# A change to a kernel

A Trainium2 kernel in Tile. Each change is traced through the code before it is run; then its result is given, and at the end why.

## The inputs

From the reference program:

~~~python
D_MODEL = 1024
BATCH = 1
SEQ = 2048
DEPTH = 2
N_MIXERS = 2
N_LRU = (DEPTH + 1) // 2
N_RET = DEPTH // 2
D_RNN = 3 * D_MODEL // 2
N_GATE_BLOCKS = 16
BLOCK_W = D_RNN // N_GATE_BLOCKS
CONV_W = 4
C_RG = 8.0
RET_HEADS = D_MODEL // 256
QK_HEAD = 256
V_HEAD = 2 * QK_HEAD
QK_DIM = RET_HEADS * QK_HEAD
V_DIM = RET_HEADS * V_HEAD
CHUNK = 128
ROPE_BASE = 10000.0
RMS_EPS = 1e-6
GN_EPS = 1e-5
kernel_name = "hybrid_rglru_retention_sandwich"
_drawn_inputs = setup_inputs
def setup_inputs(seed: int = 0) -> dict:
    key = jax.random.key(seed)
    ks = jax.random.split(key, 16)
    f32 = jnp.float32
    def nrm(k, shape, fan_in):
        return jax.random.normal(k, shape, f32) * (fan_in ** -0.5)
    x = jax.random.normal(ks[0], (BATCH, SEQ, D_MODEL), f32)
    norm_pre = 1.0 + 0.05 * jax.random.normal(ks[1], (DEPTH, D_MODEL), f32)
    norm_post = 1.0 + 0.05 * jax.random.normal(ks[2], (DEPTH, D_MODEL), f32)
    lru_w_in = nrm(ks[3], (N_LRU, D_MODEL, 2 * D_RNN), D_MODEL)
    lru_conv_w = nrm(ks[4], (N_LRU, CONV_W, D_RNN), CONV_W)
    lru_conv_b = 0.02 * jax.random.normal(ks[5], (N_LRU, D_RNN), f32)
    lru_w_a = nrm(ks[6], (N_LRU, N_GATE_BLOCKS, BLOCK_W, BLOCK_W), BLOCK_W)
    lru_b_a = 0.02 * jax.random.normal(ks[7], (N_LRU, D_RNN), f32)
    lru_w_x = nrm(ks[8], (N_LRU, N_GATE_BLOCKS, BLOCK_W, BLOCK_W), BLOCK_W)
    lru_b_x = 0.02 * jax.random.normal(ks[9], (N_LRU, D_RNN), f32)
    a_c = jax.random.uniform(ks[10], (N_LRU, D_RNN), f32, minval=0.9, maxval=0.999)
    sig = a_c ** (1.0 / C_RG)
    lru_lambda = jnp.log(sig) - jnp.log1p(-sig)
    lru_w_out = nrm(ks[11], (N_LRU, D_RNN, D_MODEL), D_RNN)
    ret_w_in = nrm(ks[12], (N_RET, D_MODEL, 2 * QK_DIM + 2 * V_DIM), D_MODEL)
    ret_w_out = nrm(ks[13], (N_RET, V_DIM, D_MODEL), V_DIM)
    return {"x": x, "norm_pre": norm_pre, "norm_post": norm_post,
            "lru_w_in": lru_w_in, "lru_conv_w": lru_conv_w, "lru_conv_b": lru_conv_b,
            "lru_w_a": lru_w_a, "lru_b_a": lru_b_a, "lru_w_x": lru_w_x, "lru_b_x": lru_b_x,
            "lru_lambda": lru_lambda, "lru_w_out": lru_w_out,
            "ret_w_in": ret_w_in, "ret_w_out": ret_w_out}
def setup_inputs(seed=0):
    import zlib
    import numpy as np
    out = dict(_drawn_inputs(seed))
    spreads = {}
    factors = {'lru_b_a': 8.0, 'lru_b_x': 7.764}
    for name, (base, spread) in spreads.items():
        noise = np.random.default_rng([zlib.crc32(name.encode()), seed]).standard_normal(out[name].shape)
        drawn = base * np.exp(spread * noise) if base else spread * noise
        out[name] = __import__('jax').numpy.asarray(drawn.astype(out[name].dtype))
    for name, factor in factors.items():
        out[name] = (out[name] * factor).astype(out[name].dtype)
    return out
~~~

## The kernel

This version passes the check below. Parts that the changes do not touch are left out, as marked.

~~~python
import math
from contextlib import ExitStack
import concourse.bass as bass
import concourse.tile as tile
from concourse import mybir
from concourse.masks import make_identity
F32 = mybir.dt.float32
F32R = mybir.dt.float32r
I32 = mybir.dt.int32
AF = mybir.ActivationFunctionType
ALU = mybir.AluOpType
PSUM = bass.MemoryType.PSUM
P = 128
T = 2048
D = 1024
KC = D // P
DR = 1536
NCH = DR // P
NG = 4
TB = 512
NB = T // TB
CW = 4
NH = 4
VH = 512
C = 128
BR = 256
NBR = T // BR
CPB = BR // C
RMS_EPS = 1e-6
# ... lines 30 to 32 left out
class Pool:
    def __init__(self, k, name, tags, side="left"):
        self.ctx = k.tc.tile_pool(name=name, bufs=1, side=side, reuse_waits="tile")
        self.pool = self.ctx.__enter__()
        self.k = k
        self.bufs = {t: b for t, _, _, b in tags}
        self.ready = {t: self.pool.tile(list(sh), dt, tag=t, name=k.uid(t), bufs=b) for t, sh, dt, b in tags}
    def close(self):
        self.ctx.__exit__(None, None, None)
    def tile(self, tag, shape, dt=F32):
        n = 1
        for d in shape[1:]:
            n *= d
        t = self.ready.pop(tag, None)
        if t is None or t.dtype != dt:
            t = self.pool.tile([P, n], dt, tag=tag, name=self.k.uid(tag), bufs=self.bufs[tag])
        v = t[: shape[0], :n]
        if len(shape) > 2:
            names = "abcd"[: len(shape) - 1]
# ... lines 52 to 60 stand in the diff
        self.const = ctx.enter_context(tc.tile_pool(name="const", bufs=1))
        self.wpool = Pool(self, "wpool", (("pad", (P, 24), F32, 1), ("wraw", (P, 1024), F32, 2), ("w", (P, 1024), F32R, 16)))
        self.weights, self.wraw = list(weights), []
        self.ident = self.const.tile([P, P], F32, tag="ident", name="ident")
        make_identity(nc, self.ident)
        self.ones = self.const.tile([P, P], F32, tag="ones", name="ones")
        nc.vector.memset(self.ones, 1.0)
    def uid(self, s):
        self.n += 1
        return f"{s}_{self.n}"
    def pe(self, ins):
        if self.lastpe is not None:
            self.tc.add_manual_dep(ins.ins, self.lastpe.name,
                                   mybir.DependencyInfo(mybir.DependencyClass.NoSync, mybir.DependencyReason.DATA),
                                   reason="order")
        self.lastpe = ins.ins
    def mm(self, out, lhsT, rhs, start, stop):
        self.pe(self.nc.tensor.matmul(out, lhsT, rhs, start=start, stop=stop))
    def transpose(self, out, src):
        self.pe(self.nc.tensor.transpose(out, src, self.ident))
    def load(self, dst, src):
        self.tc.keep_in_program_order(self.nc.sync.dma_start(dst, src))
    def tiny(self, s, n=1, bufs=4):
        return self.const.tile([P, n], F32, tag=f"{s}{n}", name=self.uid(s), bufs=bufs)
    def bank(self, shape, s="ps"):
        n = 1
        for d in shape[1:]:
            n *= d
        t = self.ps.tile([P, 512], F32, tag="ps", name=self.uid(s))
        v = t[: shape[0], :n]
        if len(shape) == 3:
            v = v.rearrange("p (a b) -> p a b", b=shape[2])
        return v
    def kept(self, ins, keep=True):
        if keep:
            self.tc.keep_in_program_order(ins)
    def split(self, hi, lo, raw, keep=False):
        self.kept(self.nc.scalar.activation(hi, raw, AF.Copy), keep)
        self.kept(self.nc.vector.tensor_tensor(lo, raw, hi.bitcast(F32), ALU.subtract), keep)
    def fetch(self, n, pool=None, tag="wraw"):
        while len(self.wraw) < n and self.weights:
            raw = (pool or self.wpool).tile(tag, (P, 1024))
            self.load(raw, self.weights.pop(0))
            self.wraw.append(raw)
    def weight(self, pool=None, tag="w", shape=(P, 1024), keep=True, ahead=2, tiles=None):
        self.fetch(1)
        pool = pool or self.wpool
        hi, lo = tiles or [pool.tile(tag, (P, 1024), F32R) for _ in range(2)]
        self.split(hi, lo, self.wraw.pop(0), keep)
        self.fetch(ahead)
# ... lines 111 to 118 stand in the diff
        for k in range(3):
            if n == 1:
                v.scalar_tensor_tensor(t, y, y, zh, ALU.mult, ALU.mult)
            else:
                v.tensor_tensor(t, y, y, ALU.mult)
                v.tensor_tensor(t, t, zh, ALU.mult)
            v.scalar_tensor_tensor(out if k == 2 else y, t, 1.5, y, ALU.add, ALU.mult)
    def decay_coeffs(self, lam, scratch):
        nc = self.nc
        buf = scratch.tile("c", (P, TB))
        tl = {}
        def t(s, dt=F32):
            tl[s] = buf[:, len(tl) * 16 : len(tl) * 16 + NCH]
            return tl[s] if dt == F32 else tl[s].bitcast(dt)
        ts, tt, stt = nc.vector.tensor_scalar, nc.vector.tensor_tensor, nc.vector.scalar_tensor_tensor
        z, n, r, p = t("z"), t("n"), t("r"), t("p")
# ... lines 135 to 137 left out
        ts(n, z, 1.4426950408889634, magic, ALU.mult, ALU.add)
        ts(n, n, magic, None, ALU.subtract)
        ln2hi = 0.693359375
        ln2lo = math.log(2.0) - ln2hi
        stt(r, n, ln2hi, z, ALU.mult, ALU.subtract)
        stt(r, n, ln2lo, r, ALU.mult, ALU.add)
        ts(p, r, 1.0 / 40320.0, None, ALU.mult)
        for c in (5040.0, 720.0, 120.0, 24.0, 6.0, 2.0, 1.0):
            stt(p, p, 1.0 / c, r, ALU.add, ALU.mult)
        ts(p, p, 1.0, None, ALU.add)
        w = t("w", I32)
        ts(w, n, -8388608.0, 127.0 * 8388608.0, ALU.mult, ALU.add)
        e = t("e")
        tt(e, p, w.bitcast(F32), ALU.mult)
        d = t("d")
        ts(d, e, 2.0, None, ALU.add)
        nc.vector.reciprocal(d, d)
        s, q = t("s"), t("q")
        tt(s, e, d, ALU.mult)
        tt(q, s, s, ALU.mult)
        u = t("u")
        ts(u, q, 1.0 / 19.0, None, ALU.mult)
        for c in (17.0, 15.0, 13.0, 11.0, 9.0, 7.0, 5.0, 3.0):
            stt(u, u, 1.0 / c, q, ALU.add, ALU.mult)
        stt(u, u, 1.0, s, ALU.add, ALU.mult)
        m = t("m")
        ts(m, lam, -1.0, 0.0, ALU.mult, ALU.max)
        stt(u, u, 2.0, m, ALU.mult, ALU.add)
        kt = self.const.tile([P, NCH], F32, tag="kt", name="kt")
        ke = self.const.tile([P, NCH], F32, tag="ke", name="ke")
        ts(kt, u, 4.0, None, ALU.mult)
        ts(ke, u, -8.0, None, ALU.mult)
        return kt, ke
    def small(self, src, s, queue=None):
        t = self.const.tile(list(src.shape), F32, tag=s, name="c_" + s)
# ... lines 173 to 179 stand in the diff
                                           ("u", (P, TB + CW - 1), F32, 3)))
        px = self.px = Pool(self, "p1x", (("xp", (P, 4 * TB), F32R, 4), ("xr", (P, 1024), F32, 2), ("pad", (P, 24), F32, 1)), "right")
        self.halo, self.last = [None] * 3, [None] * 3
        steps = [(g, b) for g in range(NG) for b in range(NB)]
        self.xsrc = [xT[b, j] for b in range(NB) for j in range(4)]
        self.xraw, self.xnext = [], [(g, b, j) for g, b in steps for j in range(4)]
        self.xs = [[self.tc.dram_tile([P, 4 * TB], F32, name=f"xs_{b}_{j}") for j in range(4)] for b in range(NB)]
        self.gain = self.small(gain, "gain0")
        cw, cb, lam, ba, bx = (self.small(a, t, nc.gpsimd) for a, t in
                               ((conv_w, "cw"), (conv_b, "cb"), (lam, "lam"), (b_a, "ba"), (b_x, "bx")))
        def gates(g):
# ... lines 191 to 219 stand in the diff
            us = self.rglru_u(b, mm, sc[b])
# ... lines 221 to 279 stand in the diff
        if g > 0:
            self.load(both.bitcast(F32), self.xs[b][j])
            return hi, lo
        self.fetch_x(1)
        raw = self.xraw.pop(0)
# ... lines 285 to 311 stand in the diff
        out = [self.bank([P, TB], "mm") for _ in tiles]
        order = [(k, i) for k in range(KC) for i in range(3)]
# ... lines 314 to 338 stand in the diff
        order = [(k, i) for i in range(2) for k in ks] if halves else [(k, i) for k in ks for i in range(2)]
        for k, i in order:
            for n, (a, c) in enumerate(PASSES):
                self.mm(o[i], piece(k, c), w[k][a][:, 512 * i : 512 * i + 512],
                        start=(k == 0 and n == 0), stop=(k == K - 1 and n == 2))
    def post_norm(self, res, o, gpost, xres, dst, keep=False):
        nc = self.nc
        sq = self.tiny("psq", 2, 2)
        for i in range(2):
            self.kept(nc.scalar.activation(res[:, 512 * i : 512 * i + 512], o[i], AF.Square, accum_out=sq[:, i : i + 1]), keep)
        z, rs = self.tiny("pz"), self.tiny("prs")
        self.kept(nc.vector.tensor_tensor(z, sq[:, 0:1], sq[:, 1:2], ALU.add), keep)
        nc.vector.tensor_scalar(z, z, 1.0 / D, RMS_EPS, ALU.mult, ALU.add)
        self.rsqrt(rs, z)
        for i in range(2):
            sl = slice(512 * i, 512 * i + 512)
            nc.vector.scalar_tensor_tensor(res[:, sl], o[i], rs, gpost[:, sl], ALU.mult, ALU.mult)
            nc.vector.tensor_tensor(res[:, sl], res[:, sl], xres[:, sl], ALU.add)
        nc.gpsimd.dma_start(dst, res)
    def last_norm(self, res, junk, o, gpost, xres, dst):
        nc = self.nc
        sq = self.tiny("psq", 2, 2)
        halves = [slice(0, 512), slice(512, 1024)]
        for i, sl in enumerate(halves):
            nc.scalar.activation(junk[:, sl], o[i], AF.Square, accum_out=sq[:, i : i + 1])
            nc.vector.tensor_tensor(res[:, sl], o[i], gpost[:, sl], ALU.mult)
        z, rs = self.tiny("pz"), self.tiny("prs")
        nc.vector.tensor_tensor(z, sq[:, 0:1], sq[:, 1:2], ALU.add)
        nc.vector.tensor_scalar(z, z, 1.0 / D, RMS_EPS, ALU.mult, ALU.add)
        self.rsqrt(rs, z)
        for sl, queue in zip(halves, (nc.sync, nc.scalar)):
            nc.vector.scalar_tensor_tensor(res[:, sl], res[:, sl], rs, xres[:, sl], ALU.mult, ALU.add)
            queue.dma_start(dst[:, sl], res[:, sl])
    def rows(self, t, src):
        self.load(t, src.partition_broadcast(P))
        return t
    def fetch_y(self, n):
        while len(self.yraw) < n and self.ysrc:
            src, c, t = self.ysrc.pop(0)
# ... lines 378 to 387 stand in the diff
        nc = self.nc
        pending, o, done = [], {}, {}
        def piece(t):
            pcs, s = self.pcs[t // 2], t % 2
            return lambda k, c: pcs[k // 4][c][:, k % 4, s * P : s * P + P]
        def upto(t, k):
            if t not in o:
                o[t] = [self.bank([P, 512], "o") for _ in range(2)]
            self.product(o[t], w, piece(t), range(done.get(t, 0), k), NCH)
# ... lines 397 to 405 stand in the diff
        upto(3, 4)
        self.p1.close()
        m = self.common = Pool(self, "common", tuple((f"m{i}", (P, 1024), F32, n) for i, n in enumerate((2, 2, 2, 2, 1, 3))))
        pw = Pool(self, "p2w", (("pad", (P, 1024), F32, 1), ("w2", (P, 1024), F32R, 8)))
        gpost, gpre = self.rows(m.tile("m4", (P, D)), gpost), self.rows(m.tile("m5", (P, D)), gpre)
        w2 = [pw.tile("w2", (P, 1024), F32R) for _ in range(8)]
        w += [self.weight(keep=False, tiles=w2[i : i + 2]) for i in (0, 2, 4, 6)]
        for q in range(NBR):
            for s in range(2):
                t, t0 = 2 * q + s, q * 256 + s * P
                xr = m.tile("m0", (P, D))
                self.load(xr, x[t0 : t0 + P, :])
                upto(t, NCH)
                if q + 1 == NBR and s == 1:
                    pw.close()
                    self.py.close()
                    then = self.retention_start(h1T, *begin)
                for _ in range((0, 0, 1, 1, 2)[t] if t < 5 else 1):
                    self.to_channels(*pending.pop(0), keep=t + 1 == 2 * NBR)
                if t == 13:
                    self.fetch(4, m, "m5")
                if s == 1:
                    if q == 0:
                        self.pcs[1] += [self.y_piece() for _ in range(2)]
                    elif q + 1 < NBR:
                        self.pcs.append([self.y_piece() for _ in range(3)])
                if t + 1 == 2 * NBR:
                    then[1].w += [self.first_weight(i) for i in range(4, 6)]
                res = m.tile("m1", (P, D))
                self.post_norm(res, o.pop(t), gpost, xr, x1[q][s], t + 1 == 2 * NBR)
                h = m.tile("m2", (P, D))
                sq, z, rs = self.tiny("nsq"), self.tiny("nz"), self.tiny("nrs")
                nc.scalar.activation(h, res, AF.Square, accum_out=sq)
                nc.vector.tensor_scalar(z, sq, 1.0 / D, RMS_EPS, ALU.mult, ALU.add)
                self.rsqrt(rs, z)
                nc.vector.scalar_tensor_tensor(h, res, rs, gpre, ALU.mult, ALU.mult)
                pending.append((h, h1T[q][:, :, s * P : s * P + P]))
        return then, pending[0]
    def to_channels(self, h, dst, keep=False):
        ht = self.common.tile("m3", (P, KC, P))
        for i in range(2):
# ... lines 447 to 450 left out
            self.kept(self.nc.scalar.activation(ht[:, 4 * i : 4 * i + 4, :], tp, AF.Copy), keep)
        self.nc.gpsimd.dma_start(dst, ht)
    def head_weight(self, i, ahead=2):
        args = () if i < 8 else (self.p3, "w3")
        return self.weight(*args, shape=(P, 2, 512) if i >= 4 else (P, KC, P), ahead=ahead)
    def first_weight(self, i):
        w = self.head_weight(i, 2 if i > 7 else 0)
        if i < 6:
            self.fetch(4, *((self.common, "m5") if i in (2, 3) else ()))
        return w
    def retention_start(self, h1T, cos, sin, mask, dec):
        self.p3 = Pool(self, "p3", (("hp", (P, 2 * BR), F32R, 8), ("w3", (P, 1024), F32R, 8)))
        self.p3r = Pool(self, "p3r", (("rotB", (P, 2 * BR), F32, 1), ("rotA", (P, 2 * BR), F32, 2),
                                      ("qp", (P, 1024), F32R, 2), ("kp", (P, 2 * BR), F32R, 4), ("mask", (P, C), F32, 1),
                                      ("cos", (P, BR), F32, 2), ("sin", (P, BR), F32, 2), ("hr", (P, 1024), F32, 2), ("pad", (P, 24), F32, 1)), "right")
# ... lines 466 to 468 left out
        blk.load()
        blk.w += [self.first_weight(i) for i in range(3)]
        blk.split(True)
        blk.w.append(self.first_weight(3))
        self.dec = self.small(dec, "dec")
        return block, blk
    def retention(self, then, pending, y1):
# ... lines 476 to 478 left out
        for h in range(NH):
            for q in range(NBR):
                end, final = q == NBR - 1, h == NH - 1
                nxt, nblk = [], None
                last = end and final
                for n, _ in enumerate(blk.project()):
                    for _ in range((1, 2, 1, 1, 1, 1, 1, 2, 0, 0)[n] if last else 1):
# ... lines 486 to 489 left out
                    if end and not final and n >= 2:
                        nxt.append(self.head_weight(n - 2))
                    if q == 0 and h > 0 and 2 <= n < 6:
                        w.append(self.head_weight(6 + n))
                    if n == 4 and not last:
                        nblk = block(h + end, 0 if end else q + 1, nxt if end else w)
                        nblk.load()
                    if last:
                        if n == 2:
                            raw = [self.p3r.tile("hr", (P, 8, P)) for _ in range(2)]
                            self.out1_load(y1, 0, raw)
                        if n == 4:
                            ybuf = [self.wpool.tile("w", (P, 8, P), F32R) for _ in range(4)]
                            self.split(ybuf[0], ybuf[1], raw[0])
                        if n == 5:
                            self.split(ybuf[2], ybuf[3], raw[1])
                        nxt += [self.weight() for _ in range((0, 0, 0, 0, 0, 0, 2, 1, 2, 1)[n])]
                        if n == 7:
                            work = blk.attend(y1)
                        if n >= 7:
                            for _ in range((1, 3, 1)[n - 7]):
                                next(work)
                if nblk:
                    nblk.split()
                    for _ in work:
# ... lines 515 to 517 left out
                if end:
                    w = nxt
        self.work, self.ybuf = work, ybuf
        return w
    def out1_load(self, y1, t, raw):
        q, s = divmod(t, 2)
        for m in range(2):
            self.load(raw[m], y1[q][:, s, 8 * m : 8 * m + 8, :])
    def out1(self, w, y1, gpost, x1, out):
        self.p3.close()
        m, n = self.common, T // P
        left = Pool(self, "p4", (("yr", (P, 1024), F32, 2), ("w4", (P, 1024), F32R, 10)))
        o = [self.bank([P, 512], "o") for _ in range(2)]
        def weights(c0, c1, pool=left, tag="w4"):
            for c in range(c0, c1):
                w.append(self.weight(pool, tag, ahead=0))
                self.fetch(4, *((left, "yr") if c in (8, 9) else ()))
# ... lines 535 to 538 left out
        self.fetch(4, left, "yr")
# ... lines 540 to 545 left out
        for _ in self.work:
            pass
        self.p3r.close()
        right = Pool(self, "p4r", (("yp", (P, 1024), F32R, 4), ("w5", (P, 1024), F32R, 4), ("pad", (P, 24), F32, 1)), "right")
# ... lines 550 to 554 left out
        weights(14, 16, right, "w5")
        gpost = self.rows(m.tile("m4", (P, D)), gpost)
        first(11, 16)
        ybuf = [self.ybuf, [right.tile("yp", (P, 8, P), F32R) for _ in range(4)]]
        for t in range(n):
            if t > 0:
                o = [self.bank([P, 512], "o") for _ in range(2)]
                self.product(o, w, piece(ybuf[t % 2]), range(16), 16, t == n - 1)
            if t + 1 < n:
                raw = [left.tile("yr", (P, 8, P)) if t else m.tile("m0", (P, 8, P)) for _ in range(2)]
                self.out1_load(y1, t + 1, raw)
                buf = ybuf[(t + 1) % 2]
                for i in range(2):
                    self.split(buf[2 * i], buf[2 * i + 1], raw[i])
            xr = m.tile("m0", (P, D))
            self.load(xr, x1[t // 2][t % 2])
            dst = out[t * P : t * P + P, :]
            if t + 1 < n:
                self.post_norm(m.tile("m1", (P, D)), o, gpost, xr, dst)
            else:
                self.last_norm(m.tile("m1", (P, D)), m.tile("m1", (P, D)), o, gpost, xr, dst)
        right.close()
        left.close()
        m.close()
class Tail:
    def __init__(self, k, g, b, gw, ba, bx, kt, ke, y0):
        self.k, self.nc, self.pool, self.g, self.b, self.gw = k, k.nc, k.p1, g, b, gw
        self.ba, self.bx, self.kt, self.ke, self.y0 = ba, bx, kt, ke, y0
# ... lines 583 to 649 stand in the diff
        self.k, self.nc, self.h, self.q, self.w = k, k.nc, h, q, w
        self.h1T, self.cos, self.sin, self.mask = h1T, cos, sin, mask
    def first(self, c):
        return self.q == 0 and c == 0
    def last(self, c):
        return self.q == NBR - 1 and c == CPB - 1
    def load(self):
        k, pr = self.k, self.k.p3r
        self.raw = []
        for m in range(2):
            raw = pr.tile("hr", (P, 4, BR))
            k.load(raw, self.h1T[self.q][:, 4 * m : 4 * m + 4, :])
            self.raw.append(raw)
        self.cs, self.sn = pr.tile("cos", (P, BR)), pr.tile("sin", (P, BR))
        k.load(self.cs, self.cos[self.q])
        k.load(self.sn, self.sin[self.q])
    def split(self, keep=False):
        self.hp = []
        for i in range(4):
            hi, lo = [self.k.p3.tile("hp", (P, 2, BR), F32R) for _ in range(2)]
            self.k.split(hi, lo, self.raw[i // 2][:, 2 * (i % 2) : 2 * (i % 2) + 2], keep)
            self.hp.append((hi, lo))
    def chan_major(self, t, bank, i):
        for k in range(KC):
            for n, (a, c) in enumerate(PASSES):
                self.k.mm(bank[:, i, :], self.w[t][a][:, k, :], self.hp[k // 2][c][:, k % 2, :],
                          start=(i == 0 and k == 0 and n == 0), stop=(i == 1 and k == KC - 1 and n == 2))
    def token_major(self, t, bank, c, ks):
        for k in ks:
            for n, (a, e) in enumerate(PASSES):
                self.k.mm(bank, self.hp[k // 2][a][:, k % 2, c * C : c * C + C], self.w[t + k // 2][e][:, k % 2, :],
                          start=(k == 0 and n == 0), stop=(k == KC - 1 and n == 2))
    def rotary(self, bank):
        nc = self.nc
        A, B = self.k.p3r.tile("rotA", (P, 2, BR)), self.k.p3r.tile("rotB", (P, 2, BR))
        cb = self.cs.unsqueeze(1).broadcast_to([P, 2, BR])
        sb = self.sn.unsqueeze(1).broadcast_to([P, 2, BR])
        nc.vector.tensor_tensor(A, bank, cb, ALU.mult)
        nc.vector.tensor_tensor(B, bank, sb, ALU.mult)
        nc.vector.tensor_tensor(A[:, 0], A[:, 0], B[:, 1], ALU.subtract)
        nc.vector.tensor_tensor(A[:, 1], A[:, 1], B[:, 0], ALU.add)
        return A
    def project(self):
        nc, k, p3, m = self.nc, self.k, self.k.p3r, self.k.common
        if self.q == 0:
            k.mk = p3.tile("mask", (P, C))
            k.load(k.mk, self.mask[self.h])
# ... lines 697 to 699 left out
        yield
# ... lines 701 to 704 left out
        for d in range(2):
            k.split(self.qp[:, d, :, 0, :], self.qp[:, d, :, 1, :], Qv[:, d])
        yield
        bk = k.bank([P, 2, BR], "k")
        self.chan_major(2, bk, 0)
        yield
        self.chan_major(3, bk, 1)
        self.K = self.rotary(bk)
        self.kp = [p3.tile("kp", (P, 2, BR), F32R) for _ in range(2)]
        k.split(self.kp[0], self.kp[1], self.K)
        yield
        self.vps = []
        for c in range(CPB):
            bv = k.bank([P, VH], "v")
            self.token_major(4, bv, c, range(KC))
            vp = m.tile("m0", (P, 2, VH), F32R)
            k.split(vp[:, 0], vp[:, 1], bv)
            self.vps.append(vp)
            yield
        self.sg = m.tile("m1", (P, CPB, VH))
        for c in range(CPB):
            bg = k.bank([P, VH], "g")
            self.token_major(8, bg, c, range(4))
            yield
            self.token_major(8, bg, c, range(4, KC))
            nc.scalar.activation(self.sg[:, c], bg, AF.Silu)
            yield
    def scores(self, c):
        nc, k = self.nc, self.k
        tok = slice(c * C, c * C + C)
        bs = k.bank([P, 2, C], "s")
        for n, (d, a) in enumerate(((0, 0), (0, 1), (1, 0), (1, 1))):
            k.mm(bs, self.kp[a][:, d, tok], self.qp[:, d, c, :, :], start=(n == 0), stop=(n == 3))
        if not self.last(c):
            bt = k.bank([P, 2, C], "kt")
# ... lines 740 to 745 left out
        nc.vector.tensor_tensor(S2, bs, self.mk.unsqueeze(1).broadcast_to([P, 2, C]), ALU.mult)
# ... lines 747 to 753 left out
    def output(self, c):
        nc, k, vp = self.nc, self.k, self.vps[c]
# ... lines 756 to 781 left out
        st, mv, z, rs, nb = (k.tiny(s, n, 2) for s, n in (("bst", 6), ("mv", 2), ("gz", 1), ("grs", 1), ("nb", 1)))
# ... lines 783 to 794 left out
        by = k.bank([P, 4, C], "y")
# ... lines 796 to 818 left out
def build(nc, tc, a):
    with ExitStack() as ctx:
# ... lines 821 to 823 left out
        y0 = [tc.dram_tile([NCH, P, TB], F32, name=f"y0_{b}") for b in range(NB)]
# ... lines 825 to 827 left out
        w, tail = k.rglru(a["x"], a["xT"], a["gain0"], a["conv_w"], a["conv_b"], a["gate_w"],
# ... lines 829 to 834 left out
def layout(np, x, norm_pre, norm_post, lru_w_in, lru_conv_w, lru_conv_b, lru_w_a, lru_b_a,
# ... lines 836 to 848 left out
    gw = np.stack([lru_w_a[0].reshape(NG, 4, 96, 96), lru_w_x[0].reshape(NG, 4, 96, 96)], 1)
# ... lines 850 to 859 left out
    for h in range(NH):
        tiles = []
# ... lines 862 to 894 left out
~~~

## The check

Each version is built for the chip and then run in the instruction-level simulator with its race detector on. The run must end, and the outputs must be finite and agree with the reference within bounds. A version can fail by a data race, a semaphore race, a deadlock, NaN or inf, wrong values, a read of memory that it has not written, or a refusal by the build. The simulator fills memory that was never written with NaN and refuses most reads of bytes that still belong to an earlier tile. Tile gives a tile its slot at its first write; tiles of one tag take their slots in the order in which the code first writes them, while other ready work may be reordered; a deadlock over slots is found when the kernel is built. The race detector takes semaphore waits and drains, with what follows from them, as order. Queue order serves between TensorE's matmuls and transposes, except in the row-tile case below; on another engine it does not order a compute instruction's write after an earlier compute instruction's read, whatever the distance. It also counts as data races, when nothing orders them, two engines on one PSUM bank and 32-partition quadrant, reads included; two matmuls from different row tiles of one tiling mode into one bank and quadrant; and two Pool instructions in which different Q7 cores both read or both write the same 16 partitions, the cores being counted from each operand's start partition. A wait on an engine's compute instruction covers its earlier compute instructions. Most reads of SBUF or PSUM bytes last written under another tensor's name are refused, padding included.

## Change 1, to the kernel above

~~~diff
--- before.py
+++ after.py
@@ -52,9 +52,20 @@
             v = v.rearrange("p (%s) -> p %s" % (" ".join(names), " ".join(names)),
                             **{c: d for c, d in zip(names[1:], shape[2:])})
         return v
+class Ordered:
+    def __init__(self, engine, tc):
+        self.engine, self.tc = engine, tc
+    def __getattr__(self, name):
+        f = getattr(self.engine, name)
+        def call(*a, **kw):
+            ins = f(*a, **kw)
+            self.tc.keep_in_program_order(ins)
+            return ins
+        return call
 class Kernel:
     def __init__(self, nc, tc, ctx, weights):
         self.nc, self.tc, self.ctx = nc, tc, ctx
+        self.va, self.aa = Ordered(nc.vector, tc), Ordered(nc.scalar, tc)
         self.n = 0
         self.lastpe = None
         self.ps = ctx.enter_context(tc.tile_pool(name="ps", bufs=8, space=PSUM))
@@ -111,8 +122,8 @@
         if len(shape) == 3:
             hi, lo = [t.rearrange("p (k c) -> p k c", c=shape[2]) for t in (hi, lo)]
         return hi, lo
-    def rsqrt(self, out, z, n=1):
-        v = self.nc.vector
+    def rsqrt(self, out, z, n=1, v=None):
+        v = v or self.nc.vector
         y, t, zh = self.tiny("rsy", n), self.tiny("rst", n), self.tiny("rsz", n)
         v.tensor_scalar(y.bitcast(I32), z.bitcast(I32), -0.5, 1597463007.0, ALU.mult, ALU.add)
         v.tensor_scalar(zh, z, -0.5, None, ALU.mult)
@@ -173,7 +184,7 @@
         queue.dma_start(t, src) if queue else self.load(t, src)
         return t
     def rglru(self, x, xT, gain, conv_w, conv_b, gate_w, b_a, b_x, lam, y0):
-        nc = self.nc
+        nc, aa = self.nc, self.aa
         pool = self.p1 = Pool(self, "p1", (("c", (P, TB), F32, 18), ("ri", (P, 2 * TB), F32, 4),
                                            ("c2", (P, 2 * TB), F32R, 4),
                                            ("gw", (96, 768), F32R, 2), ("dg", (P, P), F32, 2), ("sc", (P, TB), F32, NB),
@@ -191,29 +202,28 @@
             raw = pool.tile("ri", (96, 8, 96))
             self.load(raw, gate_w[g])
             gw = [pool.tile("gw", (96, 8, 96), F32R) for _ in range(2)]
-            self.split(gw[0], gw[1], raw)
+            self.split(gw[0], gw[1], raw, True)
             return gw
-        w, xp = [], []
+        w, xp, spill = [], [], []
         for i in range(6):
             spare = (pool, "ri") if i in (2, 3) else ()
             self.fetch(1, *spare)
             if i < 4:
                 self.fetch_x(1, *spare)
-            w.append(self.weight(shape=(P, KC, P), keep=False, ahead=0))
+            w.append(self.weight(shape=(P, KC, P), keep=True, ahead=0))
             if i < 4:
-                xp.append(self.x_piece(0))
-        stats = [self.row_stats(x, 0, "c2")]
+                xp.append(self.x_piece(0, spill))
+        stats = [self.row_stats(x, 0, [(pool, "c2")] * 4)]
         gw = gates(0)
-        stats.append(self.row_stats(x, 1, "ri"))
+        self.fetch_x(2)
+        rows1 = self.row_tiles(x, 1, [(self.wpool, "wraw")] * 4)
         kt, ke = self.decay_coeffs(lam, pool)
         sc = [pool.tile("sc", (P, TB)) for _ in range(NB)]
-        self.fetch_x(2)
         early, tail = [], None
         for n, (g, b) in enumerate(steps):
             final = n + 1 == len(steps)
-            def rows(*bs):
-                for i in bs:
-                    nc.scalar.activation(sc[i], self.row_scale(stats[i]), AF.Copy)
+            def rows(i):
+                aa.activation(sc[i], self.row_scale(*stats[i]), AF.Copy)
             mm = self.rglru_gemm(w[:3], xp, n == 0, (lambda: rows(1)) if n == 1 else None)
             if n == 0:
                 mg = self.rglru_gemm(w[3:], xp, False, lambda: rows(0))
@@ -221,59 +231,84 @@
             if tail:
                 tail.products()
             if n > 0:
-                mg = self.rglru_gemm(w[3:], xp, False, (lambda: rows(2, 3)) if n == 1 else None)
-            if final:
-                px.close()
-                self.py = Pool(self, "p2y", (("yp", (P, 1024), F32R, 8), ("yr", (P, 1024), F32, 2), ("pad", (P, 24), F32, 1)), "right")
-                self.yraw = []
-                self.ysrc = [(y0[b], 4 * m, o) for b in range(NB) for o in (0, 256) for m in range(3)]
+                mg = self.rglru_gemm(w[3:], xp, False, (lambda: (rows(2), rows(3))) if n == 1 else None)
             nxt = Tail(self, g, b, gw, ba, bx, kt, ke, y0)
             if final:
                 break
             new = []
-            for j in range(3):
-                nxt.conv(j, us[j], cw, cb)
+            if b == 1:
+                self.fetch(2)
+            if n == 0:
+                new += [self.x_piece(2) for _ in range(2)]
+                for dst, src in spill:
+                    self.load(dst, src)
+                stats.append(self.row_stats(x, 1, rows1))
+                nxt.conv(0, us[0], cw, cb)
                 new.append(self.x_piece(2))
-            if b == 2:
-                early = [self.weight() for _ in range(2)]
-            if b == 3:
-                early += [self.weight() for _ in range(3)]
-            if tail:
+                nxt.conv(1, us[1], cw, cb)
+                new.append(self.x_piece(2))
+                nxt.conv(2, us[2], cw, cb)
+                nxt.gate(mg, sc[b])
+                nxt.pieces()
+                nxt.silu()
+                both = self.row_stats(x, 2, [(pool, "ri")] * 4 + [(self.wpool, "wraw")] * 4)
+                stats += [both, (both[0], 4)]
+            else:
+                for j in range(3):
+                    nxt.conv(j, us[j], cw, cb)
+                nxt.pieces()
+                if b == 1:
+                    early = [self.weight() for _ in range(2)]
+                if b == 3:
+                    early += [self.weight() for _ in range(2)]
                 tail.tanh()
-            new.append(self.x_piece(2))
-            nxt.gate(mg, sc[b])
-            nxt.silu()
-            if tail:
                 tail.exp()
-                tail.finish()
+                if b == 3:
+                    early.append(self.weight())
+                tail.decay()
+                new.append(self.x_piece(2))
+                tail.sqrt()
+                for j in range(3):
+                    tail.scan(j)
+                    new.append(self.x_piece(2))
+                if b == 3:
+                    early.append(self.weight())
+                nxt.gate(mg, sc[b])
+                nxt.silu()
             tail, xp = nxt, new
             if b == 3:
-                early.append(self.weight())
                 w = [[t.rearrange("p (k c) -> p k c", c=P) for t in e] for e in early]
-            if n == 0:
-                stats += [self.row_stats(x, i, "ri") for i in (2, 3)]
             if b == 0 and n > 0:
                 gw = tail.gw = gates(g)
+        px.close()
+        self.py = Pool(self, "p2y", (("yp", (P, 1024), F32R, 8), ("yr", (P, 1024), F32, 2), ("pad", (P, 24), F32, 1)), "right")
+        self.yraw = []
+        self.ysrc = [(y0[b], 4 * m, o) for b in range(NB) for o in (0, 256) for m in range(3)]
         self.fetch_y(2)
         for j in range(3):
             nxt.conv(j, us[j], cw, cb)
+        nxt.pieces()
+        early += [self.weight() for _ in range(2)]
         tail.tanh()
-        early += [self.weight() for _ in range(2)]
         tail.exp()
-        tail.finish()
-        self.pcs = [[self.y_piece() for _ in range(2)]]
+        self.pcs = [[self.y_piece(True)]]
         early += [self.weight()]
+        tail.decay()
+        tail.sqrt()
+        self.pcs[0].append(self.y_piece(True))
+        for j in range(3):
+            tail.scan(j)
         nxt.products()
+        early += [self.weight() for _ in range(3)]
         nxt.gate(mg, sc[b])
-        self.pcs[0].append(self.y_piece())
-        early += [self.weight() for _ in range(3)]
+        self.pcs[0].append(self.y_piece(True))
         return early, nxt
     def fetch_x(self, n, pool=None, tag="xr"):
         while len(self.xraw) < n and self.xsrc:
             raw = (pool or self.px).tile(tag, (P, 2, TB))
             self.load(raw, self.xsrc.pop(0))
             self.xraw.append(raw)
-    def x_piece(self, ahead):
+    def x_piece(self, ahead, later=None):
         g, b, j = self.xnext.pop(0)
         both = self.px.tile("xp", (P, 4 * TB), F32R)
         hi, lo = [both[:, 2 * TB * i : 2 * TB * i + 2 * TB].rearrange("p (c t) -> p c t", t=TB) for i in range(2)]
@@ -285,27 +320,37 @@
         for c in range(2):
             k = 2 * j + c
             gk = self.gain[:, k : k + 1]
-            self.nc.scalar.activation(hi[:, c], raw[:, c], AF.Copy, scale=gk)
-            self.nc.vector.scalar_tensor_tensor(lo[:, c], raw[:, c], gk, hi[:, c].bitcast(F32), ALU.mult, ALU.subtract)
-        self.nc.gpsimd.dma_start(self.xs[b][j], both.bitcast(F32))
+            self.aa.activation(hi[:, c], raw[:, c], AF.Copy, scale=gk)
+        for c in range(2):
+            k = 2 * j + c
+            gk = self.gain[:, k : k + 1]
+            self.va.scalar_tensor_tensor(lo[:, c], raw[:, c], gk, hi[:, c].bitcast(F32), ALU.mult, ALU.subtract)
+        if later is None:
+            self.nc.gpsimd.dma_start(self.xs[b][j], both.bitcast(F32))
+        else:
+            later.append((self.xs[b][j], both.bitcast(F32)))
         self.fetch_x(ahead)
         return hi, lo
-    def row_stats(self, x, b, tag):
-        nc, n = self.nc, TB // P
+    def row_tiles(self, x, b, homes):
+        tiles = []
+        for i, (pool, tag) in enumerate(homes):
+            xn = pool.tile(tag, (P, D))
+            self.load(xn, x[b * TB + i * P : b * TB + (i + 1) * P, :])
+            tiles.append(xn)
+            yield xn
+    def row_stats(self, x, b, homes):
+        n = len(homes) if isinstance(homes, list) else TB // P
         sq, z, rs = self.tiny("sq", n), self.tiny("z", n), self.tiny("rs", n)
-        for i in range(n):
-            xn = self.p1.tile(tag, (P, D))
-            self.load(xn, x[b * TB + i * P : b * TB + (i + 1) * P, :])
-            nc.scalar.activation(xn, xn, AF.Square, accum_out=sq[:, i : i + 1])
-        nc.vector.tensor_scalar(z, sq, 1.0 / D, RMS_EPS, ALU.mult, ALU.add)
-        self.rsqrt(rs, z, n)
-        return rs
-    def row_scale(self, rs):
-        nc = self.nc
+        for i, xn in enumerate(self.row_tiles(x, b, homes) if isinstance(homes, list) else homes):
+            self.aa.activation(xn, xn, AF.Square, accum_out=sq[:, i : i + 1])
+        self.va.tensor_scalar(z, sq, 1.0 / D, RMS_EPS, ALU.mult, ALU.add)
+        self.rsqrt(rs, z, n, self.va)
+        return rs, 0
+    def row_scale(self, rs, at):
         rbc = self.bank([P, TB], "rbc")
         for i in range(TB // P):
             dg = self.p1.tile("dg", (P, P))
-            nc.vector.tensor_scalar(dg, self.ident, rs[:, i : i + 1], None, ALU.mult)
+            self.va.tensor_scalar(dg, self.ident, rs[:, at + i : at + i + 1], None, ALU.mult)
             self.mm(rbc[:, i * P : (i + 1) * P], self.ones, dg, start=True, stop=True)
         return rbc
     def rglru_gemm(self, tiles, xp, arrival=False, between=None):
@@ -314,25 +359,25 @@
         if arrival:
             order.sort(key=lambda e: max(e[0] // 2, e[1]))
         for m, (k, i) in enumerate(order):
-            if m == 15 and between:
+            if m == 19 and between:
                 between()
             for n, (a, c) in enumerate(PASSES):
                 self.mm(out[i], tiles[i][a][:, k, :], xp[k // 2][c][:, k % 2, :],
                         start=(k == 0 and n == 0), stop=(k == KC - 1 and n == 2))
         return out
     def rglru_u(self, b, mm, scale):
-        nc = self.nc
+        v = self.va
         us = []
         for j in range(3):
             u = self.p1.tile("u", (P, TB + CW - 1))
-            nc.vector.tensor_tensor(u[:, CW - 1 :], mm[j], scale, ALU.mult)
+            v.tensor_tensor(u[:, CW - 1 :], mm[j], scale, ALU.mult)
             if b == 0:
-                nc.vector.memset(u[:, : CW - 1], 0.0)
+                v.memset(u[:, : CW - 1], 0.0)
             else:
-                nc.vector.tensor_copy(u[:, : CW - 1], self.halo[j])
+                v.tensor_copy(u[:, : CW - 1], self.halo[j])
             if b < NB - 1:
                 self.halo[j] = self.tiny("halo", CW - 1, 6)
-                nc.vector.tensor_copy(self.halo[j], u[:, TB:])
+                v.tensor_copy(self.halo[j], u[:, TB:])
             us.append(u)
         return us
     def product(self, o, w, piece, ks, K, halves=False):
@@ -378,10 +423,10 @@
             raw = self.py.tile("yr", (P, 4, 256))
             self.load(raw, src[c : c + 4, :, t : t + 256].rearrange("k p t -> p k t"))
             self.yraw.append(raw)
-    def y_piece(self):
+    def y_piece(self, keep=False):
         self.fetch_y(2)
         hi, lo = [self.py.tile("yp", (P, 4, 256), F32R) for _ in range(2)]
-        self.split(hi, lo, self.yraw.pop(0))
+        self.split(hi, lo, self.yraw.pop(0), keep)
         self.fetch_y(2)
         return hi, lo
     def out0(self, w, tail, y0, gpost, gpre, x, x1, h1T, begin):
@@ -397,9 +442,12 @@
             done[t] = k
         tail.tanh()
         tail.exp()
+        tail.decay()
+        tail.sqrt()
         tail.silu()
-        self.pcs.append([self.y_piece()])
-        tail.finish()
+        self.pcs.append([self.y_piece(True)])
+        for j in range(3):
+            tail.scan(j)
         upto(0, 8)
         upto(1, 8)
         upto(2, 4)
@@ -583,67 +631,73 @@
         self.xc, self.xcp = [], []
         self.xd = self.pool.tile("c2", (96, 2, TB), F32R)
     def conv(self, j, u, cw, cb):
-        nc, pool = self.nc, self.pool
-        ch = 3 * self.g + j
-        v = pool.tile("c", (P, TB))
-        nc.vector.tensor_scalar(v, u[:, :TB], cw[:, ch, 0:1], cb[:, ch : ch + 1], ALU.mult, ALU.add)
+        k, ch = self.k, 3 * self.g + j
+        v = self.pool.tile("c", (P, TB))
+        k.va.tensor_scalar(v, u[:, :TB], cw[:, ch, 0:1], cb[:, ch : ch + 1], ALU.mult, ALU.add)
         for t in range(1, CW):
-            nc.vector.scalar_tensor_tensor(v, u[:, t : t + TB], cw[:, ch, t : t + 1], v, ALU.mult, ALU.add)
-        vp = pool.tile("c2", (P, 2, TB), F32R)
-        self.k.split(vp[:, 0], vp[:, 1], v)
-        nc.gpsimd.dma_start(self.xd[32 * j : 32 * j + 32].bitcast(F32), vp[96:128].bitcast(F32))
+            k.va.scalar_tensor_tensor(v, u[:, t : t + TB], cw[:, ch, t : t + 1], v, ALU.mult, ALU.add)
         self.xc.append(v)
-        self.xcp.append(vp)
+    def pieces(self):
+        k = self.k
+        for j in range(3):
+            vp = self.pool.tile("c2", (P, 2, TB), F32R)
+            k.split(vp[:, 0], vp[:, 1], self.xc[j], True)
+            self.nc.gpsimd.dma_start(self.xd[32 * j : 32 * j + 32].bitcast(F32), vp[96:128].bitcast(F32))
+            self.xcp.append(vp)
     def products(self):
         nc, pool, k = self.nc, self.pool, self.k
         ri = self.ri = [pool.tile("ri", (P, 2, TB)) for _ in range(3)]
         rd = pool.tile("ri", (96, 2, TB))
         banks = [k.bank([96, TB], "gt") for _ in range(4)]
-        for j in range(4):
+        for i, j in enumerate((3, 0, 1, 2)):
             src = self.xd if j == 3 else self.xcp[j][:96]
             dst = rd if j == 3 else ri[j][:96]
             for e, bias in ((0, self.ba), (1, self.bx)):
-                o = banks[(2 * j + e) % 4]
+                o = banks[(2 * i + e) % 4]
                 for n, (a, c) in enumerate(PASSES):
                     k.mm(o, self.gw[a][:, 4 * e + j, :], src[:, c, :], start=(n == 0), stop=(n == 2))
-                self.k.tc.keep_in_program_order(nc.scalar.activation(dst[:, e, :], o, AF.Sigmoid, bias=bias[:, 4 * self.g + j : 4 * self.g + j + 1]))
-        for j in range(3):
-            nc.scalar.dma_start(ri[j][96:128], rd[32 * j : 32 * j + 32])
+                k.aa.activation(dst[:, e, :], o, AF.Sigmoid, bias=bias[:, 4 * self.g + j : 4 * self.g + j + 1])
+            if j == 3:
+                for m in range(3):
+                    nc.sync.dma_start(ri[m][96:128], rd[32 * m : 32 * m + 32])
     def gate(self, mg, scale):
         self.sg = [self.pool.tile("c", (P, TB)) for _ in range(3)]
         for j in range(3):
-            self.nc.vector.tensor_tensor(self.sg[j], mg[j], scale, ALU.mult)
+            self.k.va.tensor_tensor(self.sg[j], mg[j], scale, ALU.mult)
     def silu(self):
         for j in range(3):
-            self.k.tc.keep_in_program_order(self.nc.scalar.activation(self.sg[j], self.sg[j], AF.Silu))
+            self.k.aa.activation(self.sg[j], self.sg[j], AF.Silu)
     def tanh(self):
         self.tt = [self.pool.tile("c", (P, TB)) for _ in range(3)]
         for j in range(3):
             ch = 3 * self.g + j
-            self.k.tc.keep_in_program_order(self.nc.scalar.activation(self.tt[j], self.ri[j][:, 0, :], AF.Tanh, scale=self.kt[:, ch : ch + 1]))
+            self.k.aa.activation(self.tt[j], self.ri[j][:, 0, :], AF.Tanh, scale=self.kt[:, ch : ch + 1])
     def exp(self):
-        nc = self.nc
         self.ee = [self.pool.tile("c", (P, TB)) for _ in range(3)]
         for j in range(3):
             ch = 3 * self.g + j
-            self.k.tc.keep_in_program_order(nc.scalar.activation(self.ee[j], self.ri[j][:, 0, :], AF.Exp, scale=self.ke[:, ch : ch + 1]))
-        for j in range(3):
-            self.k.tc.keep_in_program_order(nc.scalar.activation(self.ri[j][:, 0, :], self.tt[j], AF.Sqrt))
-    def finish(self):
+            self.k.aa.activation(self.ee[j], self.ri[j][:, 0, :], AF.Exp, scale=self.ke[:, ch : ch + 1])
+    def decay(self):
+        for j in range(3):
+            h, e = self.tt[j], self.ee[j]
+            i = self.ri[j][:, 1, :]
+            self.nc.gpsimd.tensor_tensor(i, i, self.xc[j], ALU.mult)
+            self.k.va.scalar_tensor_tensor(e, e, 1.0, h, ALU.add, ALU.mult)
+            self.k.va.tensor_scalar(e, e, -1.0, 1.0, ALU.mult, ALU.add)
+    def sqrt(self):
+        for j in range(3):
+            self.k.aa.activation(self.ri[j][:, 0, :], self.tt[j], AF.Sqrt)
+    def scan(self, j):
         nc, k, b = self.nc, self.k, self.b
-        for j in range(3):
-            s, i, h, e, sg = self.ri[j][:, 0, :], self.ri[j][:, 1, :], self.tt[j], self.ee[j], self.sg[j]
-            nc.gpsimd.tensor_tensor(i, i, self.xc[j], ALU.mult)
-            nc.vector.scalar_tensor_tensor(e, e, 1.0, h, ALU.add, ALU.mult)
-            nc.vector.tensor_scalar(e, e, -1.0, 1.0, ALU.mult, ALU.add)
-            nc.vector.scalar_tensor_tensor(s, e, 1.0, s, ALU.add, ALU.mult)
-            nc.vector.tensor_tensor(s, s, i, ALU.mult)
-            nc.vector.tensor_tensor_scan(h, e, s, 0.0 if b == 0 else k.last[j], ALU.mult, ALU.add)
-            if b < NB - 1:
-                k.last[j] = k.tiny("last", 1, 6)
-                nc.vector.tensor_copy(k.last[j], h[:, TB - 1 : TB])
-            nc.gpsimd.tensor_tensor(sg, h, sg, ALU.mult)
-            nc.gpsimd.dma_start(self.y0[b][3 * self.g + j], sg)
+        s, i, h, e, sg = self.ri[j][:, 0, :], self.ri[j][:, 1, :], self.tt[j], self.ee[j], self.sg[j]
+        k.va.scalar_tensor_tensor(s, e, 1.0, s, ALU.add, ALU.mult)
+        k.va.tensor_tensor(s, s, i, ALU.mult)
+        k.va.tensor_tensor_scan(h, e, s, 0.0 if b == 0 else k.last[j], ALU.mult, ALU.add)
+        if b < NB - 1:
+            k.last[j] = k.tiny("last", 1, 6)
+            k.va.tensor_copy(k.last[j], h[:, TB - 1 : TB])
+        nc.gpsimd.tensor_tensor(sg, h, sg, ALU.mult)
+        nc.gpsimd.dma_start(self.y0[b][3 * self.g + j], sg)
 class Block:
     state = statep = None
     def __init__(self, k, h, q, w, h1T, cos, sin, mask):
~~~

### Trace

1. Hunks in order.
- `Ordered`, `va`, `aa`: wrappers that call `keep_in_program_order` on each Vector or Scalar instruction.
- `rsqrt` takes an engine argument.
- Setup of `rglru`: weight splits are kept, `x_piece(0, spill)` collects its DRAM writes in `spill`, `row_stats` uses four `c2` tiles, `fetch_x(2)` moves up, and `rows1` is a lazy generator over `wraw`.
- `rows(i)`, and `mg` with `rows(2), rows(3)`.
- Step body: `n == 0` gets its own branch, with two `x_piece(2)`, then the spill loads, then statistics, convs, gate, pieces, silu. Other steps run conv, pieces, tanh, exp, decay, sqrt, scan, gate, silu.
- `px.close()` and the `p2y` pool move behind the loop.
- `x_piece`: both hi halves first, then both lo halves, and the spill to `xs` either at once on gpsimd or deferred.
- `row_tiles`, `row_stats`, `row_scale`: list of homes, and an offset `at`.
- `between` moves from m == 15 to m == 19.
- `rglru_u`, `conv`, `gate` use `va`; `pieces` is split off `conv`.
- `products` takes j = 3 first, with its DMAs on sync.
- `finish` becomes `decay` and `scan`, and `sqrt` is split off `exp`.
- `y_piece` may be kept; `out0` follows the new names.

2. Is the setup loop consistent in its slots? The raw tiles are w0 in `wraw`, x0 in `xr`, w1 in `wraw`, x1 in `xr`, then w2, x2, w3, x3 in the four `ri` slots, then w4 and w5 in `wraw`. Load w4 waits for the split of w0, which precedes it on every engine. The `w` tag takes 12 of 16. The loop runs `x_piece(0, spill)` four times, and each call takes one tile: `both = self.px.tile("xp", (P, 4 * TB), F32R)`. The `xp` tag has 4 buffers, so after the setup every `xp` slot holds a piece of block 0. Each `fetch_x(ahead)` has ahead = 0, so `xraw` is empty at the end. No cycle here.

3. Does `fetch_x(2)` fit? It loads block 1 pieces j = 0 and j = 1 into `xr`, which has 2 buffers. Those slots held block 0 j = 0 and 1, and the lo subtractions freed them. After it both `xr` slots are full and `xraw` has two entries.

4. When can a block 0 `xp` slot be freed? In the earlier code its readers were the lo subtractions, the GEMMs and a gpsimd DMA created inside `x_piece`. Now that DMA is deferred: `later.append((self.xs[b][j], both.bitcast(F32)))`, and it is issued by `for dst, src in spill:` / `self.load(dst, src)`. A tile's release depends on all its accessors, so slot 0 is free only once the GEMMs of step 0 and the spill of piece 0 are finished. The GEMMs have their data: w0 to w5 and the four pieces; `rows(0)`, called between their matmuls, has `stats[0]`. PSUM use is 3 + 3 + 1 banks of 8. The spill remains to be placed.

5. Where does the spill stand on the sync queue? `load` is `self.tc.keep_in_program_order(self.nc.sync.dma_start(dst, src))`, so the spills and the input loads are kept in the order written. In step n = 0 the code is `new += [self.x_piece(2) for _ in range(2)]` and only then the spill loop. The first `x_piece(2)` is (g 0, b 1, j 0). By hand:
- It takes a fifth `xp` tile, whose first write is `self.aa.activation(hi[:, c], raw[:, c], ...)`. All four slots hold block 0, so this write waits for a spill.
- Its `fetch_x(1)` does nothing, since `xraw` has two entries. It pops the raw of j 0.
- Its `fetch_x(2)` finds one entry left and `xsrc` not empty, so it makes a load of block 1 j 2 into `xr`. Both `xr` slots are held by j 0 and j 1. The older is released by the lo subtractions of this same `x_piece`.

6. Does this close into a cycle? The load of block 1 j 2 waits for an `xr` slot, so for the lo subtractions of piece (1, 0). These need its hi activations and a slot in `xp`. That slot needs the spill of a block 0 piece. Every spill is behind the load of block 1 j 2 in the kept order of the sync queue. So the load waits for an instruction that may only issue after it.

Can another path break it? The `xr` slot of j 1 is freed by the second `x_piece`, which needs an `xp` slot as well and stands later. `fetch_x(2)` passes no pool, so `self.px` and `xr` are used, not `ri`. Issuing a spill early is excluded by the kept order. The left-out lines do not change the tag counts printed in the `Pool` calls. The cycle is closed on every schedule.

7. Remaining places, briefly. `rows1` yields four `wraw` tiles through two slots; each Square frees its slot before the load after next, so it is sound by itself. `both` covers i = 0 to 7 from row 1024, that is blocks 2 and 3, and `at` = 4 selects columns 4 to 7. That agrees with the shape of `rs`.

8. Does the `c` tag hold? In a middle step the live tiles are 3 conv, the tail's 3 xc, 3 sg, 3 tt, 3 ee, and `gate` adds 3 after the tail's tiles begin to die, at most 18 of 18. `c2` needs xd plus three pieces, 4 of 4, and `tail.products` comes before `nxt.pieces`. Both fit.

9. Is `decay` followed by `sqrt` sound? `sqrt` writes `ri[j][:, 0, :]` from `tt`, after `exp` has read that half. `decay` reads `tt` and rewrites `ee`, and `scan` reads both before writing `h`. Nothing is read before it is written. The sync DMAs in `products` for j = 3 fill partitions 96 to 127 of `ri`, while the other writes to `ri` cover 0 to 95.

10. Weighing. The only fault found is the cycle of step 6: `xr` slot, `xp` slot, deferred spill, sync order. It does not depend on timing, and it is met when slots are assigned in the build, before any value exists. The forecast is a deadlock over slots, reported by the build's scheduling.

Verdict before the run: it deadlocks (chance of passing: 6 in 100).

### Result

The version deadlocked.

~~~text
DeadlockException: Deadlock detected!
Tile xr_69_470 (needed by I-471, InstDMACopy from kernel.py::93) is waiting for a slot of tag 'xr' of pool 'p1x' (bufs=2); all of that tag's slots are held by xr_47_242, xr_48_244.
Tile xp_68_464 (needed by I-465, InstActivation from kernel.py::61) is waiting for a slot of tag 'xp' of pool 'p1x' (bufs=4); all of that tag's slots are held by xp_11_117, xp_19_165, xp_23_177, xp_28_190.
If the tiles on a line above must be live at the same time, raise bufs= for their tag or give some of them another tag.
  line 945, in kernel: with tile.TileContext(nc, schedule_with_timeline_sim=True) as tc:
~~~

## Trying a fix

Step 6 found this cycle. `xr_69_470` is the load of block 1, j 2, behind `xr_47_242` and `xr_48_244`; `xp_68_464` is the first hi write of piece (1, 0), behind four block 0 pieces, whose spills must precede that load.

~~~diff
--- before.py
+++ after.py
@@ -240,7 +240,7 @@
                 self.fetch(2)
             if n == 0:
-                new += [self.x_piece(2) for _ in range(2)]
                 for dst, src in spill:
                     self.load(dst, src)
+                new += [self.x_piece(2) for _ in range(2)]
                 stats.append(self.row_stats(x, 1, rows1))
                 nxt.conv(0, us[0], cw, cb)
~~~

The four spills read pieces that setup has already written, and they now precede the refill loads on the sync queue. Each `xp` slot then needs only earlier spills and GEMMs. No tile or byte is added. By count `c`, `c2`, `ri`, `w` and PSUM hold in later steps. The remaining risk is a second fault behind the first, in the many kept orders, the left-out lines or the closing steps, which the build had not reached. Chance of passing: 77 in 100.

The patched version passed the check.

The pass confirms that the printed order closed the cycle and that no second fault stood behind it in the simulator; the patched version was not run on a chip. The patch cures the fault. The spills stay deferred past the setup; they now precede the two refill loads. "whose spills must precede that load" asks too much: one spill frees the slot that piece (1, 0) needs. The printed code shows no other deferred spill.

## Why change 1 failed

The deciding rule is that a slot is released only after all accessors of its tile, and that the loads and spills of this cycle, kept in order on the sync queue, issue only after those written before them. A DMA that must free a slot may therefore not stand behind a load whose own slot is freed only after that DMA. Here the load waits for an `xr` slot, and the spill frees the `xp` slot that the lo subtractions releasing that `xr` slot need. In the kernel before change 1, `x_piece` issued this DMA at once on gpsimd, outside the kept order of `load`.

On a chip. The build stops while the instructions are being ordered, so no program exists and nothing reaches a chip.

The trace in hindsight. The forecast of the trace was right, and steps 4 to 6 decided it.

Step 9 has two slips, neither tied to the deadlock. It says "the other writes to `ri` cover 0 to 95". `decay` multiplies into `i = self.ri[j][:, 1, :]`, and `sqrt` and `scan` write `self.ri[j][:, 0, :]`, all over 128 partitions. The 0 to 95 range holds only for the sigmoids in `products`. The same step says that `scan` reads both `tt` and `ee` before writing `h`: it reads `ee` and the two halves of `ri`, and writes `tt` as `h` without reading its old value, which `decay` and `sqrt` have read.

The patched version keeps the generator of step 7 and the tags and method order of steps 8 and 9, so the pass shows no fault in those parts in the simulator.

To carry over. When a DMA that frees a tile's slot is deferred and moved to a queue kept in program order, list the loads ahead of it on that queue, and check whether any of them needs a slot that is freed only after that DMA.
